# A change to a kernel

A Trainium2 kernel in raw Bass. Each change is traced through the code before it is run; then its result is given, and at the end why.

## The inputs

From the reference program:

~~~python
D_MODEL = 1024
BATCH = 1
SEQ = 256
DEPTH = 2
GRID_W = 64
CTX_LEN = 256
ROPE_THETA = 10000.0
NORM_EPS = 1e-6
SUBLN_EPS = 1e-5
LN_EPS = 1e-5
Q_BLOCK = 128
A_GROUPS = 8
A_WIDTH = D_MODEL // 2
A_GROUP_DIM = A_WIDTH // A_GROUPS
A_CHUNK = 128
B_HEADS = 4
B_HEAD_DIM = 64
B_V_DIM = 2 * B_HEAD_DIM
B_WIDTH = B_HEADS * B_V_DIM
B_QK = B_HEADS * 2 * B_HEAD_DIM
EVEN_IN = 3 * A_WIDTH + 2 * B_QK + 2 * B_WIDTH
EVEN_MIX = A_WIDTH + B_WIDTH
EVEN_SPLITS = (A_WIDTH, 2 * A_WIDTH, 3 * A_WIDTH, 3 * A_WIDTH + B_QK,
               3 * A_WIDTH + 2 * B_QK, 3 * A_WIDTH + 2 * B_QK + B_WIDTH)
C_HEADS = 8
C_NOPE = 128
C_ROPE = 64
C_V = 128
C_Q_RANK = 256
C_KV_RANK = 128
C_WIDTH = C_HEADS * C_V
ODD_IN = C_Q_RANK + C_KV_RANK + C_ROPE + C_WIDTH
ODD_SPLITS = (C_Q_RANK, C_Q_RANK + C_KV_RANK, C_Q_RANK + C_KV_RANK + C_ROPE)
N_EVEN = (DEPTH + 1) // 2
N_ODD = DEPTH // 2
F32 = jnp.float32
HEAD_DIM = 64
HEADS_A = 8
HEADS_B = 8
HEADS_C = 8
WIDTH = HEADS_A * HEAD_DIM
def setup_inputs(seed=0):
    out = dict(first_inputs(seed))
    for name, value in second_inputs(seed + 1).items():
        if name != "x":
            out[name + "_2"] = value
    return out
def setup_inputs(seed=0):
    import zlib
    import numpy as np
    out = dict(_drawn_inputs(seed))
    spreads = {}
    factors = {'norm_w': 8.0,
     'ada_b': 5.768,
     'a_bs': 8.0,
     'a_ln_w': 8.0,
     'a_ln_b': 8.0,
     'b_lq1': 8.0,
     'b_lk1': 4.053,
     'b_lq2': 189.136,
     'b_lk2': 8.0,
     'b_subln_w': 8.0,
     'c_q_norm_w': 8.0,
     'c_wq_b': 2.697,
     'c_kv_norm_w': 8.0,
     'final_w': 2.702,
     'norm_gain_2': 4.118,
     'forget_bias_2': 2.866}
    for name, (base, spread) in spreads.items():
        noise = np.random.default_rng([zlib.crc32(name.encode()), seed]).standard_normal(out[name].shape)
        drawn = base * np.exp(spread * noise) if base else spread * noise
        out[name] = __import__('jax').numpy.asarray(drawn.astype(out[name].dtype))
    for name, factor in factors.items():
        out[name] = (out[name] * factor).astype(out[name].dtype)
    return out
~~~

## The kernel

This version passes the check below. Parts that the changes do not touch are left out, as marked.

~~~python
from contextlib import ExitStack
import numpy as np
import concourse.bass as bass
import concourse.mybir as mybir
F32 = mybir.dt.float32
F32R = mybir.dt.float32r
I32 = mybir.dt.int32
ALU = mybir.AluOpType
ACT = mybir.ActivationFunctionType
AX_X = mybir.AxisListType.X
P = 128
D = 1024
KT = D // P
# ... lines 14 to 19 stand in the diff
A_WIDTH = 512
B_HEADS, B_HEAD_DIM = 4, 64
# ... lines 22 to 26 left out
QK_SCALE = 0.125
HEADS, HEAD_DIM, WIDTH = 8, 64, 512
# ... lines 29 to 33 left out
IDX_SCALE = float(HEADS) ** -0.5 * float(HEAD_DIM) ** -0.5
TOPK = 64
LAYERS_2 = 2
MASKED = -1e30
TAKEN = -3e38
NRAW, NSPLIT, NBANK = 4, 3, 3
WEL = 1024
V_C, V_CCTX, V_NORM, V_ADAB, V_FINAL, V_GAIN2, V_FGAIN2, V_SUBLN, V_QN, V_KVN, V_END = (
    0, 8, 16, 32, 80, 88, 104, 112, 113, 115, 116)
K_AXC, K_AXS, K_PRC, K_PRS, K_ID, K_MASK, K_CUM, K_END = 0, 256, 512, 768, 1024, 1152, 1408, 1664
CAUSAL, FORGET, SELECT = 0, 2, 1
BRANCH_ORDER = (CAUSAL, FORGET, SELECT)
NTRIP = 12
def constants():
    pos = np.arange(SEQ)
# ... lines 49 to 51 left out
    col = (pos % GRID_W).astype(np.float32)[:, None] * inv[None, :]
# ... lines 53 to 68 left out
PR_SHUFFLE = [(i + 8) % 16 if i < 16 else i for i in range(32)]
# ... lines 70 to 88 left out
    last = {"av": "act", "au": "act", "bv": "act", "bq": "act", "bk": "act", "az": "dve", "bz": "dve", "eout": "dve",
            "ckv": "act", "kr": "act", "cq": "act", "cz": "dve", "oout": "dve",
            "qi": "act", "q": "act", "k": "act", "v": "act", "g": "dve", "merge": "act", "out": "dve"}
# ... lines 92 to 103 left out
NADA = 3 * KT
# ... lines 105 to 130 left out
G2_OF = {(k, i): g for g, (k, i, e, c) in enumerate(G2)}
# ... lines 132 to 146 left out
AHEAD = 2
# ... lines 148 to 160 left out
L0_SPLITS = {25: [4], 26: [5, 0], 27: [6, 1], 28: [7, 2], 29: [3]}
MIX_ORDER = [i for s in sorted(L0_SPLITS) for i in L0_SPLITS[s]]
# ... lines 163 to 172 stand in the diff
MERGE_SLOT = {B2_CHUNKS.index(("branch", (2, mp))) + 2: [2 * mp, 2 * mp + 1] for mp in range(4)}
ROPES1, ROPES2 = 2 * B_HEADS + 1 + 4, 1 + 4 + 2 * 8
def h_rope_index(kind, pair):
    before = sum(BRANCH_ORDER[p // 4] != FORGET for p in range(pair))
# ... lines 177 to 258 left out
    b, pair = i // 4, i % 4
# ... lines 260 to 270 left out
def build_program(nc, t, out):
    with ExitStack() as ctx:
# ... lines 273 to 276 left out
        def sem(name):
            return ctx.enter_context(nc.semaphore(name))
        x_t = sb("x_t", [P, KT, TOK])
        h_hi, h_lo = sb("h_hi", [P, KT, TOK], F32R), sb("h_lo", [P, KT, TOK], F32R)
# ... lines 281 to 285 left out
        ones = sb("ones", [P, P])
        vec = sb("vec", [P, V_END])
# ... lines 288 to 291 left out
        scr = sb("scr", [P, 2, TOK])
# ... lines 293 to 296 left out
        rope = sb("rope", [P, 2, SEQ])
        terms2 = sb("terms2", [P, 2, SEQ])
        shuf, cosx = terms2[:, 0, :], terms2[:, 1, :]
        ntmp = sb("ntmp", [P, 4, SEQ])
        rs_v = ntmp[:, 0:2, :].rearrange("p a n -> p (a n)")
        rs_t = terms2[:, :, :].rearrange("p a n -> p (a n)")
        rs = sb("rs", [P, TOK])
        col = sb("col", [P, 4, 4])
        gain2_0 = sb("gain2_0", [P, KT])
# ... lines 306 to 342 left out
        acc_h = work[:, 9216:9728].rearrange("p (r n) -> p r n", r=2)
# ... lines 344 to 348 left out
        wf = work[:, 11904:11936].rearrange("p (i c) -> p i c", i=2)
        lf = work[:, 11936:11952].rearrange("p (i c) -> p i c", i=2)
# ... lines 351 to 356 left out
        qi_h, ki_h = x_t[:, 0:4, CTX], x_t[:, 4, CTX]
        g_hi = m_hi[:, 0:NTRIP * SEQ].rearrange("p (t n) -> p t n", t=NTRIP)
# ... lines 359 to 365 stand in the diff
        misc_split = [(misc_raw[:, :, 0:HEAD_DIM].rearrange("p k (a m) -> p k a m", a=1).broadcast_to([P, KT, 2, HEAD_DIM]),
                       *key_parts), (misc_raw[:, :, HEAD_DIM:N_SMALL], few_parts[0][:], few_parts[1][:])]
        y_tok = work[:, 0:2048].rearrange("p (i c) -> p i c", i=2)
        y_cm = work[:, 2048:4096].rearrange("p (k n) -> p k n", k=KT)
        pj, sc, tr, ac = ps("pj", [P, NBANK, 512]), ps("sc", [P, 2, 512]), ps("tr", [P, 2, 512]), ps("ac", [P, 512])
        landed = [sem(f"landed{i}") for i in range(NRAW)]
# ... lines 372 to 378 left out
        hi_done, lo_done = sem("hi_done"), sem("lo_done")
        proj_done = sem("proj_done")
        freed = {"act": sem("freed_act"), "dve": sem("freed_dve")}
        tr_done, tr_free = sem("tr_done"), sem("tr_free")
        rs_raw = sem("rs_raw")
        sq_done, sq_added = sem("sq_done"), sem("sq_added")
# ... lines 385 to 390 stand in the diff
        ln_stat, ln_rstd, ln_set = sem("ln_stat"), sem("ln_rstd"), sem("ln_set")
        sc_mix, sc_mixed = sem("sc_mix"), sem("sc_mixed")
        pr_set, m_hi_set, m_lo_set = sem("pr_set"), sem("m_hi_set"), sem("m_lo_set")
        sc_done, max_set, exp_set, prob_set = sem("sc_done"), sem("max_set"), sem("exp_set"), sem("prob_set")
        pv_done, o_set = sem("pv_done"), sem("o_set")
# ... lines 396 to 398 left out
        misc_hi, misc_lo, misc_mm, misc_set = sem("misc_hi"), sem("misc_lo"), sem("misc_mm"), sem("misc_set")
        fx_set, fe_set, lf_set = sem("fx_set"), sem("fe_set"), sem("lf_set")
        decay_hi, decay_left, decay_set = sem("decay_hi"), sem("decay_left"), sem("decay_set")
        is_done, is_relu, is_acc = sem("is_done"), sem("is_relu"), sem("is_acc")
        sc2_done, neg_set, exp2_set, prob2_set, pv2_done, o2_set = (
            sem("sc2_done"), sem("neg_set"), sem("exp2_set"), sem("prob2_set"), sem("pv2_done"), sem("o2_set"))
        og_set, g_hi_set, g_lo_set = sem("og_set"), sem("g_hi_set"), sem("g_lo_set")
        mg_set, mg_hi, mg_lo = sem("mg_set"), sem("mg_hi"), sem("mg_lo")
        y_gain, y_turned, y_act, y_dve = sem("y_gain"), sem("y_turned"), sem("y_act"), sem("y_dve")
# ... lines 408 to 413 stand in the diff
            return POS_OF_CHUNK[c] if lay is None else RB + lay * C2 + c
# ... lines 415 to 437 left out
        def freed_at(g, lay):
            groups, free = (G1, FREE1) if lay is None else (G2, FREE2)
            who = groups[g][2]
            return freed[who], (0 if lay is None else FREED1[who] + lay * FREED2[who]) + free[g]
# ... lines 442 to 533 left out
        def _(act):
            steps = [0]
            def after(ins):
                steps[0] += 1
                ins.then_inc(act_step, 1)
                act.wait_ge(act_step, steps[0])
            def split_hi(r):
                if r >= RB + LAYERS_2 * C2:
                    return
                act.wait_ge(landed[r % NRAW], 16 * (r // NRAW + 1))
                if chunk_at(r) == "ada":
                    if STREAM1[r][1] >= 2:
                        act.wait_ge(proj_done, G1_OF[("ada", STREAM1[r][1] - 2)] + 1)
                elif weight_number(r) >= NSPLIT:
                    act.wait_ge(proj_done, LAST_GROUP[weight_number(r) - NSPLIT] + 1)
                for src, hi, _ in split_pieces(r):
                    last = nc.scalar.activation(hi, src, ACT.Copy)
                last.then_inc(hi_done, 1)
            def rsqrt(use, n, count, eps):
                nc.scalar.activation(rs_v[:, 0:n], tr[:, use % 2, 0:n], ACT.Identity, bias=eps[:, 0:1],
                                     scale=1.0 / count).then_inc(tr_free, 1)
# ... lines 555 to 561 left out
            def norm_hi(u, k, cols, shift):
                act.wait_ge(n_tmp, u + 1)
                if shift is None:
                    nc.scalar.activation(h_hi[:, k, cols], ntmp[:, u % 4, :], ACT.Copy).then_inc(n_hi, 1)
                else:
                    nc.scalar.activation(h_hi[:, k, cols], ntmp[:, u % 4, :], ACT.Identity,
                                         bias=shift).then_inc(n_hi, 1)
# ... lines 569 to 574 stand in the diff
                    last = nc.scalar.activation(hi, src, ACT.Copy)
# ... lines 576 to 763 left out
            for s in range(L1_IN + L1_DRAIN):
# ... lines 765 to 789 left out
                if s in L1_PAIR:
                    for u in (2 * L1_PAIR[s], 2 * L1_PAIR[s] + 1):
# ... lines 792 to 794 left out
                        nc.scalar.activation(expd[:, u % 2, :], sc[:, u % 2, :], ACT.Exp, bias=small[:, n % 8:n % 8 + 1],
                                             accum_out=small[:, 8 + n % 8:9 + n % 8]).then_inc(exp_set, 1)
# ... lines 797 to 802 stand in the diff
                if 1 <= m < KT:
                    split_hi(POS_OF_CHUNK[C0 + L1_IN + m] + AHEAD)
                if m == MISC_M:
                    misc_split_hi(0)
            for lay in range(LAYERS_2):
                def h_evacuate(c):
                    for kind, i, _ in chunk_groups(*B2_CHUNKS[c]):
                        g = G2_OF[(kind, i)]
                        src = bank(g)[:, 0:SEQ]
                        if kind in ("y", "out"):
# ... lines 813 to 819 stand in the diff
                                dst = q_h if kind == "q" else k_h
                                nc.scalar.activation(dst[:, i % NQK, :], src, ACT.Copy, scale=scale).then_inc(freed["act"], 1)
# ... lines 822 to 825 left out
                        elif kind == "g":
                            if i >= 2:
                                act.wait_ge(*freed_at(G2_OF[("g", i - 2)], lay))
                            nc.scalar.activation(tanh[:, i % 2, 0:SEQ], src, ACT.Tanh, scale=0.5).then_inc(tanh_set, 1)
                        elif kind == "merge":
                            b, m = i
                            if m >= 4:
                                act.wait_ge(*freed_at(G2_OF[("y", (b, m - 4))], lay))
# ... lines 834 to 840 stand in the diff
                    at = TB + lay * NT2 + use
                    src = tr[:, (TB + use) % 2, :]
                    if kind == "misc":
# ... lines 844 to 849 stand in the diff
                    elif kind == "v":
                        turned(at, v_h[:, i % NQK, :], src[:, 0:SEQ])
                    else:
# ... lines 853 to 863 stand in the diff
                    while n_turn2 < NT2 and TURNS2[n_turn2][0] == s - 1:
# ... lines 865 to 867 left out
                    if t is not None:
                        act.wait_ge(pv2_done, lay * NTRIP + t + 1)
                        nc.scalar.activation(o_h[:, t, :], ac[:, SEQ * (t % 2):SEQ * (t % 2) + SEQ], ACT.Copy).then_inc(o2_set, 1)
                    if s >= 2 and s - 2 < C2 and s <= B2_IN + 1 and B2_CHUNKS[s - 2][0] == "g":
                        i = B2_CHUNKS[s - 2][1]
                        act.wait_ge(og_set, lay * NTRIP + i + 1)
# ... lines 874 to 891 stand in the diff
                        for n in (2 * m, 2 * m + 1):
                            if n >= 2:
                                act.wait_ge(is_acc, lay * 16 + 2 * (n - 1))
                            nc.scalar.activation(relu[:, n % 2, :], sc[:, n % 2, 0:384], ACT.Relu).then_inc(is_relu, 1)
# ... lines 896 to 905 left out
                                    .then_inc(exp2_set, 1)
# ... lines 907 to 912 stand in the diff
                                                 scale=vec[:, V_FGAIN2 + m - 1:V_FGAIN2 + m]).then_inc(y_gain, 1)
# ... lines 914 to 916 left out
            act.wait_ge(col_set, 3 + LAYERS_2)
# ... lines 918 to 920 left out
        def _(dve):
            steps = [0]
            def after(ins):
                steps[0] += 1
                ins.then_inc(dve_step, 1)
                dve.wait_ge(dve_step, steps[0])
            def split_lo(r):
                if r >= RB + LAYERS_2 * C2:
                    return
                dve.wait_ge(hi_done, r + 1)
                for src, hi, lo in split_pieces(r):
                    last = nc.vector.tensor_tensor(lo, src, hi.bitcast(F32), ALU.subtract)
                last.then_inc(lo_done, 1)
# ... lines 934 to 953 left out
                return newton(y, term, v)
# ... lines 955 to 968 stand in the diff
                after(column_rsqrt(y2, v, term))
# ... lines 970 to 977 left out
            def norm_tmp(u, k, cols, gain, spread):
                nc.vector.scalar_tensor_tensor(ntmp[:, u % 4, :], x_t[:, k, cols], gain, sc[:, 0, spread], ALU.mult,
                                               ALU.mult).then_inc(n_tmp, 1)
            def norm_lo(u, k, cols, shift):
                dve.wait_ge(n_hi, u + 1)
                hi = h_hi[:, k, cols].bitcast(F32)
                if shift is None:
                    nc.vector.tensor_tensor(h_lo[:, k, cols], ntmp[:, u % 4, :], hi, ALU.subtract).then_inc(n_lo, 1)
                else:
                    nc.vector.scalar_tensor_tensor(h_lo[:, k, cols], ntmp[:, u % 4, :], shift, hi, ALU.add,
                                                   ALU.subtract).then_inc(n_lo, 1)
            def rotate(src, dst, cos, sin, shuffle):
                if rotations[0]:
                    dve.wait_ge(rope_out, rotations[0])
                rotations[0] += 1
                nc.vector.tensor_tensor(cosx, src, cos, ALU.mult)
                after(nc.vector.stream_shuffle(shuf, src, shuffle))
                after(nc.vector.tensor_tensor(shuf, shuf, sin, ALU.mult))
# ... lines 996 to 1001 stand in the diff
                    last = nc.vector.tensor_tensor(lo, src, hi.bitcast(F32), ALU.subtract)
# ... lines 1003 to 1009 left out
            def ada_finish(q):
# ... lines 1011 to 1013 left out
                dst, src = mod[:, layer, m0:m0 + 2, :], bank(g)[:, 0:8].rearrange("p (e a) -> p e a", e=2)
                col = V_ADAB + NADA * layer + m0
# ... lines 1016 to 1185 left out
            for s in range(L1_IN + L1_DRAIN):
# ... lines 1187 to 1223 left out
                if s in L1_PAIR:
                    for u in (2 * L1_PAIR[s], 2 * L1_PAIR[s] + 1):
# ... lines 1226 to 1229 left out
                        after(nc.vector.reciprocal(small[:, 16 + j:17 + j], small[:, 8 + j:9 + j]))
                        nc.vector.tensor_scalar(prob[:, u % 2, :], expd[:, u % 2, :], small[:, 16 + j:17 + j], None, ALU.mult)\
# ... lines 1232 to 1237 stand in the diff
                    proj_ready(dve, g, None)
                    nc.vector.scalar_tensor_tensor(x_t[:, m - 1, LAT], bank(g)[:, LAT], mod[:, 1, 2 * KT + m - 1, 0:1],
                                                   x_t[:, m - 1, LAT], ALU.mult, ALU.add).then_inc(freed["dve"], 1)
                if m >= 2:
# ... lines 1242 to 1267 stand in the diff
                            dve.wait_ge(tanh_set, 16 + lay * NTRIP + i + 1)
                            a, b = ntmp[:, 2 * (i % 2), :], ntmp[:, 2 * (i % 2) + 1, :]
                            nc.vector.scalar_tensor_tensor(a, tanh[:, i % 2, 0:SEQ], 1.0, bank(g)[:, 0:SEQ], ALU.add,
                                                           ALU.mult).then_inc(freed["dve"], 1)
                            dve.wait_ge(*freed_at(g, lay))
                            dve.wait_ge(o2_set, lay * NTRIP + i + 1)
                            nc.vector.scalar_tensor_tensor(b, a, 0.5, o_h[:, i, :], ALU.mult, ALU.mult).then_inc(og_set, 1)
                        elif kind == "y":
# ... lines 1276 to 1278 left out
                            dst = acc_h[:, m % 2, :] if b == 0 else ntmp[:, m % 2, :]
# ... lines 1280 to 1283 left out
                            if b:
                                dve.wait_ge(*freed_at(g, lay))
                                add = nc.vector.tensor_tensor(acc_h[:, m % 2, :], acc_h[:, m % 2, :], dst, ALU.add)
                                if b == 2:
                                    add.then_inc(mg_set, 1)
                                else:
# ... lines 1290 to 1296 stand in the diff
                def index_add(n):
                    dve.wait_ge(is_relu, lay * HEADS + n + 1)
# ... lines 1299 to 1312 left out
                def head_scores(u):
                    branch = BRANCH_ORDER[u // 8]
# ... lines 1315 to 1317 left out
                    for i, (a, b) in enumerate(tile_cols):
                        bias = sel[:, a:b] if branch == SELECT else masks[i]
                        col = 2 * (u % 4) + i
                        nc.vector.tensor_tensor_reduce(neg_s[:, u % 2, a:b], sc[:, u % 2, a:b], bias, -1.0, 3e38, ALU.add,
                                                       ALU.min, small[:, col:col + 1]).then_inc(neg_set, 1)
                def head_normalise(u):
# ... lines 1324 to 1326 left out
                    for i, (a, b) in enumerate(tile_cols):
                        nc.vector.tensor_scalar(expd[:, u % 2, a:b], expd[:, u % 2, a:b], small[:, 16 + j + i:17 + j + i], None,
# ... lines 1329 to 1348 stand in the diff
                        nc.vector.tensor_tensor(g_lo[:, i, :], ntmp[:, 2 * (i % 2) + 1, :], g_hi[:, i, :].bitcast(F32),
# ... lines 1350 to 1357 stand in the diff
                    if t is not None:
                        head_scores(2 * t)
# ... lines 1360 to 1371 stand in the diff
                        for a in DECAY_ROWS:
                            last = nc.vector.tensor_scalar(lf_rows[:, :, a:a + HEADS], lf, -1.0, None, ALU.mult)
                        last.then_inc(lf_set, 1)
                        if lay == 0:
                            after(nc.vector.tensor_tensor(decay_rest[:, 0:HEADS], ident[:, 0:HEADS], ident[:, 64:64 + HEADS],
                                                          ALU.add))
# ... lines 1378 to 1383 stand in the diff
                        dve.wait_ge(tr_free, turn + 1)
                        nc.vector.tensor_tensor(decay[96:N_DECAY, :], decay_rest[96:N_DECAY, :],
                                                decay[96:N_DECAY, :].bitcast(F32), ALU.subtract).then_inc(decay_set, 1)
# ... lines 1387 to 1393 left out
                    if s == TOPK_SLOT + TOPK // 8:
# ... lines 1395 to 1401 stand in the diff
                        h_evacuate(B2_IN + m - 1)
                    if m >= 2:
# ... lines 1404 to 1409 stand in the diff
            for i in range(2):
                nc.vector.tensor_scalar(y_tok[:, i, 0:512], y_bank(i, 0), col[:, 2, i:i + 1], None, ALU.mult).then_inc(y_dve, 1)
        @block.tensor
        def _(pe):
# ... lines 1414 to 1421 left out
            def chunk_terms(kind, i, c, lay):
                wh, wl = split_views(pos(c, lay))
# ... lines 1424 to 1431 stand in the diff
                if kind == "oout":
                    return [(wh[:, k, :], wl[:, k, :], m_hi[:, SEQ * k:SEQ * k + SEQ], m_lo[:, SEQ * k:SEQ * k + SEQ])
# ... lines 1434 to 1443 left out
                if kind == "qr":
                    a = slice(2 * P, 3 * P)
                    return [(wh[:, k, a], wl[:, k, a], cqn_hi[:, k, :], cqn_lo[:, k, :]) for k in range(kt)], SEQ
# ... lines 1447 to 1453 stand in the diff
                if part[0] == 0:
                    pe.wait_ge(lo_done, pos(c, lay) + 1)
                for kind, i, _ in chunk_groups(*chunks[c]):
                    g = of[(kind, i)]
                    terms, n = chunk_terms(kind, i, c, lay)
                    kt = len(terms)
                    k0, k1 = int(part[0] * kt), int(part[1] * kt)
                    if k0 == 0:
                        group_bank_free(pe, g, lay)
                    for n_k in range(k0, k1):
                        k = order[n_k]
                        if moving is not None:
                            pe.wait_ge(moving[0], moving[1](k))
                        last = products(bank(g)[:, 0:n], terms[k], n_k == 0, n_k == kt - 1)
                    if k1 == kt:
                        last.then_inc(proj_done, 1)
# ... lines 1470 to 1481 left out
            def condition_turn(q):
                g = G1_OF[("adat", q)]
                pe.wait_ge(*freed_at(G1_OF[("ada", q)], None))
# ... lines 1485 to 1487 left out
                                               const[0:4, K_ID:K_ID + 4])
# ... lines 1489 to 1499 stand in the diff
                pe.wait_ge(col_set, s + 1)
                for i in range(nt):
                    last = nc.tensor.matmul(sc[:, 0, P * i:P * i + P], col[:, 2, i:i + 1].broadcast_to([P, P]), ident,
                                            start=True, stop=True)
                last.then_inc(rs_set, 1)
# ... lines 1505 to 1684 left out
            out_part((0, 1, 2), 4, 6)
# ... lines 1686 to 1693 stand in the diff
                        pe.wait_ge(tr_free, TB + lay * NT2 + use - 1)
                    return tr[:, (TB + use) % 2, :]
                HALVES = (slice(0, 64), slice(64, 128))
                def index_scores(m):
                    pe.wait_ge(rope_out, ROPES1 + lay * ROPES2 + m + 2)
                    if m >= 1:
                        pe.wait_ge(is_relu, lay * HEADS + 2 * m)
                    for e, rows in enumerate(HALVES):
                        nc.tensor.matmul(sc[:, e, 0:128], qi_h[rows, m, 0:P], ki_h[rows, 0:P], start=True, stop=True)
                    for e, rows in enumerate(HALVES):
# ... lines 1704 to 1710 stand in the diff
                    else:
                        pe.wait_ge(rope_out, ROPES1 + lay * ROPES2 + h_rope_index("k", pair) + 1)
                    if pair >= 1:
                        pe.wait_ge(neg_set, lay * 48 + 4 * pair)
# ... lines 1715 to 1739 left out
                    last.then_inc(pv2_done, 1)
# ... lines 1741 to 1752 stand in the diff
                for s in range(B2_IN + B2_DRAIN):
                    if s in IDX_SLOT:
                        index_scores(IDX_SLOT[s])
                    if s in PAIR_SLOT:
# ... lines 1757 to 1764 stand in the diff
                            last = nc.tensor.transpose(bank_t[:, N_FEW * i:N_FEW * i + N_FEW], misc_sb[:, P * i:P * i + P],
# ... lines 1766 to 1798 left out
                for m in range(KT):
# ... lines 1800 to 1809 stand in the diff
_INS = ['x', 'c', 'ctx', 'c_ctx', 'norm_w', 'ada_w', 'ada_b', 'even_w_in', 'a_ws', 'a_bs', 'a_ln_w', 'a_ln_b',
# ... lines 1811 to 1831 left out
~~~

## The check

Each version is built for the chip and then run in the instruction-level simulator with its race detector on. The run must end, and the outputs must be finite and agree with the reference within bounds. A version can fail by a data race, a semaphore race, a deadlock, NaN or inf, wrong values, a read of memory that it has not written, or a refusal by the build. The simulator fills memory that was never written with NaN and refuses most reads of bytes that still belong to an earlier tile.

## Change 1, to the kernel above

~~~diff
--- before.py
+++ after.py
@@ -14,6 +14,7 @@
 SEQ = 256
 TOK = 512
 LAT, CTX = slice(0, SEQ), slice(SEQ, TOK)
+NORMED, EARLY = (LAT, CTX), (CTX, LAT)
 GRID_W = 64
 NORM_EPS = 1e-6
 LN_EPS = 1e-5
@@ -163,10 +164,12 @@
 L1_FREE = L1_CHUNKS.index(("wkv", 0)) + 1
 CQ_STAT, KV_STAT = 2, 3
 MISC_M, MISC_SLOT = 4, 40
-IDX_SLOT = {3 + 2 * m: m for m in range(HEADS // 2)}
+IDX_SLOT = {5: 0, 7: 1, 9: 2, 10: 3}
 PAIR_SLOT = {11 + 3 * t: t for t in range(NTRIP)}
 TOPK_SLOT = 12
-DECAY_SLOT = 6
+DECAY_SLOT = 7
+FEW_SLOT = 3
+X_SLOT = {52 + k: k for k in range(KT)}
 DECAY_ROWS = (0, 64, 96)
 N_DECAY = 104
 B2_IN, B2_DRAIN = C2 - KT, 2
@@ -359,7 +362,7 @@
         g_lo = m_lo[:, 0:NTRIP * SEQ].rearrange("p (t n) -> p t n", t=NTRIP)
         fbias = sb("fbias", [P, LAYERS_2, HEADS])
         pick = sb("pick", [P, HEADS], F32R)
-        decay = h_hi[:, 0, CTX]
+        decays = [h_hi[:, 0, EARLY[lay]] for lay in range(LAYERS_2)]
         misc_raw = prob[:, :, :].rearrange("p a (k m) -> p (a k) m", m=P)[:, :, 0:N_SMALL]
         key_parts = [w[:, 3072:4096].rearrange("p (k a m) -> p k a m", k=KT, a=2) for w in (m_hi, m_lo)]
         few_parts = [sb("few_hi", [P, KT, N_FEW], F32R), sb("few_lo", [P, KT, N_FEW], F32R)]
@@ -385,6 +388,7 @@
         stat_mm, col_set, rs_set = sem("stat_mm"), sem("col_set"), sem("rs_set")
         n_tmp, n_hi, n_lo = sem("n_tmp"), sem("n_hi"), sem("n_lo")
         x_set = sem("x_set")
+        gain_set, early_hi, early_lo = sem("gain_set"), sem("early_hi"), sem("early_lo")
         act_step, dve_step = sem("act_step"), sem("dve_step")
         rope_in, rope_out = sem("rope_in"), sem("rope_out")
         tanh_set = sem("tanh_set")
@@ -408,6 +412,11 @@
         block = ctx.enter_context(nc.Block())
         def bank(g):
             return pj[:, g % NBANK, :]
+        def layer_gain(lay, k):
+            c = V_GAIN2 + KT * lay + k
+            return vec[:, c:c + 1] if lay else gain2_0[:, k:k + 1]
+        def square_sums(s, nt):
+            return sc[:, 1, 0:nt] if s in (2, 3) else ac[:, 0:nt]
         def y_bank(i, half):
             return (tr, sc)[half][:, i, :]
         def pos(c, lay):
@@ -569,6 +578,11 @@
             def turned(use, dst, src):
                 act.wait_ge(tr_done, use + 1)
                 nc.scalar.activation(dst, src, ACT.Copy).then_inc(tr_free, 1)
+            def early_h_hi(lay, k):
+                if k == 0 and lay == 0:
+                    act.wait_ge(gain_set, 1)
+                nc.scalar.activation(h_hi[:, k, EARLY[lay]], x_t[:, k, LAT], ACT.Copy, scale=layer_gain(lay, k))\
+                    .then_inc(early_hi, 1)
             def misc_split_hi(lay):
                 act.wait_ge(misc_in, 16 * (lay + 1))
                 for src, hi, _ in misc_split:
@@ -797,6 +811,7 @@
             for m in range(KT + 1):
                 if m >= 1:
                     act.wait_ge(*freed_at(G1_OF[("oout", m - 1)], None))
+                    early_h_hi(0, m - 1)
                     square(2, m - 1, x_t[:, m - 1, LAT], SEQ)
                     nc.scalar.activation(scr[:, (m - 1) % 2, SEQ:TOK], x_t[:, m - 1, LAT], ACT.Square,
                                          scale=vec[:, V_FINAL + m - 1:V_FINAL + m]).then_inc(sq_done, 1)
@@ -813,7 +828,7 @@
                             continue
                         proj_ready(act, g, lay)
                         if kind == "qi":
-                            h_rope_input(1 + i, 1.0, src)
+                            nc.scalar.activation(qi_h[:, i, :], src, ACT.Copy).then_inc(freed["act"], 1)
                         elif kind in ("q", "k"):
                             scale = QK_SCALE if kind == "q" else 1.0
                             if BRANCH_ORDER[i // 4] == FORGET:
@@ -834,7 +849,7 @@
                             nc.scalar.activation(gate_h[:, gate_slot(b, m), :], src, ACT.Tanh, scale=0.5)\
                                 .then_inc(freed["act"], 1)
                 def h_rope_input(i, scale, src):
-                    act.wait_ge(rope_out, ROPES1 + lay * ROPES2 + max(i - 1, 0))
+                    act.wait_ge(rope_out, ROPES1 + lay * ROPES2 + (i - 1 if i >= 7 else 0))
                     nc.scalar.activation(rope[:, i % 2, :], src, ACT.Copy, scale=scale).then_inc(freed["act"], 1)
                 def h_turned(use):
                     kind, i = TR2[use]
@@ -844,6 +859,7 @@
                         turned(at, wf, src[:, 0:2 * N_FEW].rearrange("p (i c) -> p i c", i=2))
                     elif kind == "cf":
                         act.wait_ge(tr_done, at + 1)
+                        decay = decays[lay]
                         nc.scalar.activation(decay[0:N_DECAY, :], src[0:N_DECAY, 0:SEQ], ACT.Copy).then_inc(decay_hi, 1)
                         act.wait_ge(decay_left, lay + 1)
                         nc.scalar.activation(decay[64:N_DECAY, :], decay_rest[64:N_DECAY, :], ACT.Copy).then_inc(tr_free, 1)
@@ -853,11 +869,11 @@
                         if i >= 2:
                             act.wait_ge(pv2_done, lay * NTRIP + i // 2)
                         turned(at, prob_t[:, i % 2, 0:384], src[:, 0:384])
-                for k in range(KT):
-                    norm_hi(4 * KT + lay * KT + k, k, LAT, None)
+                act.wait_ge(misc_mm, 2 * lay + 1)
+                nc.scalar.activation(ki_h, ac[:, 0:SEQ], ACT.Copy).then_inc(misc_set, 1)
+                split_hi(pos(0, lay) + AHEAD)
                 act.wait_ge(misc_mm, 2 * lay + 2)
                 act.wait_ge(rope_out, ROPES1 + lay * ROPES2)
-                nc.scalar.activation(rope[:, 0, :], ac[:, 0:SEQ], ACT.Copy).then_inc(misc_set, 1)
                 nc.scalar.activation(misc_sb, ac[0:N_FEW, SEQ:TOK], ACT.Copy).then_inc(misc_set, 1)
                 n_turn2 = 0
                 for s in range(B2_IN + B2_DRAIN):
@@ -874,18 +890,21 @@
                         nc.scalar.activation(g_hi[:, i, :], ntmp[:, 2 * (i % 2) + 1, :], ACT.Copy).then_inc(g_hi_set, 1)
                     for m in MERGE_SLOT.get(s, []):
                         act.wait_ge(mg_set, lay * KT + m + 1)
-                        nc.scalar.activation(h_hi[:, m, CTX], acc_h[:, m % 2, :], ACT.Copy, scale=0.5).then_inc(mg_hi, 1)
+                        nc.scalar.activation(h_hi[:, m, EARLY[lay]], acc_h[:, m % 2, :], ACT.Copy, scale=0.5).then_inc(mg_hi, 1)
                     if 1 <= s <= B2_IN:
                         h_evacuate(s - 1)
                     if s == MISC_SLOT and lay + 1 < LAYERS_2:
                         misc_split_hi(lay + 1)
-                    if s == 2:
+                    if s == FEW_SLOT + 1:
                         act.wait_ge(fx_set, lay + 1)
                         after(nc.scalar.activation(lfa, lf, ACT.Abs))
                         after(nc.scalar.activation(lfa, lfa, ACT.Exp, scale=-1.0))
                         nc.scalar.activation(lfa, lfa, ACT.Ln, bias=ones[:, 0:1]).then_inc(fe_set, 1)
-                    if s < B2_IN:
+                    if 1 <= s < B2_IN:
                         split_hi(pos(s, lay) + AHEAD)
+                    if s in (1, 2):
+                        for k in range(4 * (s - 1), 4 * s):
+                            norm_hi(4 * KT + lay * KT + k, k, NORMED[lay], None)
                     if s in IDX_SLOT:
                         m = IDX_SLOT[s]
                         act.wait_ge(is_done, lay * (HEADS // 2) + m + 1)
@@ -907,6 +926,8 @@
                 for m in range(KT + 1):
                     if m >= 1:
                         act.wait_ge(*freed_at(G2_OF[("out", m - 1)], lay))
+                        if lay + 1 < LAYERS_2:
+                            early_h_hi(lay + 1, m - 1)
                         square(3 + lay, m - 1, x_t[:, m - 1, LAT], SEQ).then_inc(sq_done, 1)
                         if lay == LAYERS_2 - 1:
                             nc.scalar.activation(y_cm[:, m - 1, :], x_t[:, m - 1, LAT], ACT.Copy,
@@ -955,14 +976,15 @@
             def norm_rsqrt(s, nt):
                 v, term, y = col[:, 0, 0:nt], col[:, 1, 0:nt], col[:, 2, 0:nt]
                 dve.wait_ge(stat_mm, s + 1)
-                after(nc.vector.tensor_scalar(v, ac[:, 0:nt], 1.0 / D, NORM_EPS, ALU.mult, ALU.add))
+                after(nc.vector.tensor_scalar(v, square_sums(s, nt), 1.0 / D, NORM_EPS, ALU.mult, ALU.add))
                 column_rsqrt(y, v, term).then_inc(col_set, 1)
             def two_norms_rsqrt(s, nt):
                 v, term, y = col[:, 0, 0:nt], col[:, 1, 0:nt], col[:, 2, 0:nt]
                 dve.wait_ge(stat_mm, s + 1)
-                after(nc.vector.tensor_scalar(v, ac[:, 0:nt], 1.0 / D, NORM_EPS, ALU.mult, ALU.add))
+                sums = square_sums(s, 2 * nt)
+                after(nc.vector.tensor_scalar(v, sums[:, 0:nt], 1.0 / D, NORM_EPS, ALU.mult, ALU.add))
                 after(column_rsqrt(y, v, term))
-                after(nc.vector.scalar_tensor_tensor(v, ac[:, nt:2 * nt], 1.0 / D, y, ALU.mult, ALU.mult))
+                after(nc.vector.scalar_tensor_tensor(v, sums[:, nt:2 * nt], 1.0 / D, y, ALU.mult, ALU.mult))
                 after(nc.vector.tensor_tensor(v, v, y, ALU.mult))
                 after(nc.vector.tensor_scalar(v, v, NORM_EPS, None, ALU.add))
                 y2 = col[:, 2, nt:2 * nt]
@@ -996,6 +1018,10 @@
                 nc.vector.tensor_tensor(dst, cosx, shuf, ALU.add).then_inc(rope_out, 1)
             ax_cos, ax_sin = const[:, K_AXC:K_AXC + SEQ], const[:, K_AXS:K_AXS + SEQ]
             pr_cos, pr_sin = const[:, K_PRC:K_PRC + SEQ], const[:, K_PRS:K_PRS + SEQ]
+            def early_h_lo(lay, k):
+                dve.wait_ge(early_hi, lay * KT + k + 1)
+                nc.vector.scalar_tensor_tensor(h_lo[:, k, EARLY[lay]], x_t[:, k, LAT], layer_gain(lay, k),
+                                               h_hi[:, k, EARLY[lay]].bitcast(F32), ALU.mult, ALU.subtract).then_inc(early_lo, 1)
             def misc_split_lo(lay):
                 dve.wait_ge(misc_hi, lay + 1)
                 for src, hi, lo in misc_split:
@@ -1232,6 +1258,9 @@
                             .then_inc(prob_set, 1)
                 if 1 <= s <= L1_IN:
                     split_lo(POS_OF_CHUNK[C0 + s] + AHEAD)
+            nc.vector.tensor_tensor(gain2_0[:], vec[:, V_FINAL:V_FINAL + KT], vec[:, V_GAIN2:V_GAIN2 + KT], ALU.mult)\
+                .then_inc(gain_set, 1)
+            dve.wait_ge(gain_set, 1)
             for m in range(KT + 1):
                 if m >= 1:
                     g = G1_OF[("oout", m - 1)]
@@ -1242,26 +1271,22 @@
                     add_square(2, m - 2, TOK)
                 if 1 <= m < KT:
                     split_lo(POS_OF_CHUNK[C0 + L1_IN + m] + AHEAD)
+                if m >= 1:
+                    early_h_lo(0, m - 1)
                 if m == MISC_M:
                     misc_split_lo(0)
             add_square(2, KT - 1, TOK)
-            after(nc.vector.tensor_tensor(gain2_0[:], vec[:, V_FINAL:V_FINAL + KT], vec[:, V_GAIN2:V_GAIN2 + KT], ALU.mult))
             two_norms_rsqrt(2, 2)
             tile_cols = ((0, 128), (128, 384))
             for lay in range(LAYERS_2):
                 masks = (mask[:, P:SEQ], mask)
                 def h_rotate(i, g, dst):
-                    if g is None:
-                        dve.wait_ge(misc_set, 2 * lay + 1)
-                    else:
-                        dve.wait_ge(*freed_at(g, lay))
-                    rotate(rope[:, i % 2, :], dst, pr_cos, pr_sin, PR_SHUFFLE)
+                    dve.wait_ge(*freed_at(g, lay))
+                    rotate(rope[:, i % 2, :] if i >= 5 else dst, dst, pr_cos, pr_sin, PR_SHUFFLE)
                 def h_evacuate(c):
                     for kind, i, _ in chunk_groups(*B2_CHUNKS[c]):
                         g = G2_OF[(kind, i)]
-                        if kind == "qi":
-                            h_rotate(1 + i, g, qi_h[:, i, :])
-                        elif kind in ("q", "k") and BRANCH_ORDER[i // 4] != FORGET:
+                        if kind in ("q", "k") and BRANCH_ORDER[i // 4] != FORGET:
                             h_rotate(h_rope_index(kind, i), g, (q_h if kind == "q" else k_h)[:, i % NQK, :])
                         elif kind == "g":
                             proj_ready(dve, g, lay)
@@ -1290,7 +1315,7 @@
                                     after(add)
                         elif kind == "out":
                             if lay == 0 and i == 0:
-                                dve.wait_ge(x_set, KT)
+                                dve.wait_ge(x_set, KT + 1)
                             proj_ready(dve, g, lay)
                             nc.vector.tensor_tensor(x_t[:, i, LAT], bank(g)[:, 0:SEQ], x_t[:, i, LAT], ALU.add)\
                                 .then_inc(freed["dve"], 1)
@@ -1329,20 +1354,38 @@
                                                 ALU.mult).then_inc(prob2_set, 1)
                 if lay > 0:
                     norm_rsqrt(2 + lay, 2)
-                gains = vec[:, V_GAIN2 + KT:V_GAIN2 + 2 * KT] if lay else gain2_0
+                factor = slice(0, SEQ) if lay else slice(SEQ, TOK)
+                rs_col = col[:, 2, 0:2] if lay else col[:, 2, 2:4]
+                def h_norm(k0, k1):
+                    for k in range(k0, k1):
+                        u = 4 * KT + lay * KT + k
+                        if k < KT:
+                            nc.vector.scalar_tensor_tensor(ntmp[:, u % 4, :], x_t[:, k, LAT], layer_gain(lay, k),
+                                                           sc[:, 0, factor], ALU.mult, ALU.mult).then_inc(n_tmp, 1)
+                        if k >= 1:
+                            norm_lo(u - 1, k - 1, NORMED[lay], None)
+                split_lo(pos(0, lay) + AHEAD)
                 dve.wait_ge(rs_set, 3 + lay)
-                for k in range(KT + 1):
-                    u = 4 * KT + lay * KT + k
-                    if k < KT:
-                        norm_tmp(u, k, LAT, gains[:, k:k + 1], slice(0, SEQ) if lay else slice(SEQ, TOK))
-                    if k >= 1:
-                        norm_lo(u - 1, k - 1, LAT, None)
-                if lay == 0:
-                    for k in range(KT):
+                h_norm(0, 5)
+                for s in range(B2_IN + B2_DRAIN):
+                    if s in (1, 2):
+                        split_lo(pos(s, lay) + AHEAD)
+                    if s == 1:
+                        h_norm(5, KT + 1)
+                    if s == 2:
+                        if lay == 0:
+                            nc.vector.tensor_scalar(rs[:, 0:SEQ], sc[:, 0, 0:SEQ], 1.0, None, ALU.mult).then_inc(x_set, 1)
+                        dve.wait_ge(misc_set, 2 * lay + 1)
+                        after(nc.vector.tensor_tensor(ki_h, ki_h, sc[:, 0, factor], ALU.mult))
+                        rotate(ki_h, ki_h, pr_cos, pr_sin, PR_SHUFFLE)
+                    if s in (3, 4):
+                        for i in (2 * (s - 3), 2 * (s - 3) + 1):
+                            h_rotate(1 + i, G2_OF[("qi", i)], qi_h[:, i, :])
+                    if lay == 0 and s in X_SLOT:
+                        k = X_SLOT[s]
+                        dve.wait_ge(x_set, 1)
                         nc.vector.scalar_tensor_tensor(x_t[:, k, LAT], x_t[:, k, LAT], vec[:, V_FINAL + k:V_FINAL + k + 1],
-                                                       sc[:, 0, 0:SEQ], ALU.mult, ALU.mult).then_inc(x_set, 1)
-                h_rotate(0, None, ki_h)
-                for s in range(B2_IN + B2_DRAIN):
+                                                       rs[:, 0:SEQ], ALU.mult, ALU.mult).then_inc(x_set, 1)
                     if 2 <= s <= B2_IN + 1 and B2_CHUNKS[s - 2][0] == "g":
                         i = B2_CHUNKS[s - 2][1]
                         dve.wait_ge(g_hi_set, lay * NTRIP + i + 1)
@@ -1350,8 +1393,8 @@
                                                 ALU.subtract).then_inc(g_lo_set, 1)
                     for m in MERGE_SLOT.get(s, []):
                         dve.wait_ge(mg_hi, lay * KT + m + 1)
-                        nc.vector.scalar_tensor_tensor(h_lo[:, m, CTX], acc_h[:, m % 2, :], 0.5, h_hi[:, m, CTX].bitcast(F32),
-                                                       ALU.mult, ALU.subtract).then_inc(mg_lo, 1)
+                        nc.vector.scalar_tensor_tensor(h_lo[:, m, EARLY[lay]], acc_h[:, m % 2, :], 0.5,
+                                                       h_hi[:, m, EARLY[lay]].bitcast(F32), ALU.mult, ALU.subtract).then_inc(mg_lo, 1)
                     if s - 1 in PAIR_SLOT:
                         head_normalise(2 * PAIR_SLOT[s - 1] + 1)
                     t = PAIR_SLOT.get(s)
@@ -1360,12 +1403,16 @@
                         head_scores(2 * t + 1)
                     if 1 <= s <= B2_IN:
                         h_evacuate(s - 1)
-                    if s == 1:
+                    if s == FEW_SLOT:
                         dve.wait_ge(tr_free, TB + lay * NT2 + TR2_OF[("misc", 0)] + 1)
-                        nc.vector.tensor_tensor(lf, wf[:, :, 8:16],
-                                                fbias[:, lay:lay + 1, :].broadcast_to([P, 2, HEADS]), ALU.add).then_inc(fx_set, 1)
-                        after(nc.vector.tensor_scalar(wf[:, :, 0:8], wf[:, :, 0:8], IDX_SCALE, None, ALU.mult))
-                    if s == 2:
+                        for i in range(2):
+                            last = nc.vector.scalar_tensor_tensor(lf[:, i, :], wf[:, i, 8:16], rs_col[:, i:i + 1],
+                                                                  fbias[:, lay, :], ALU.mult, ALU.add)
+                        last.then_inc(fx_set, 1)
+                        after(nc.vector.scalar_tensor_tensor(col[:, 3, 0:2], rs_col, IDX_SCALE, rs_col, ALU.mult, ALU.mult))
+                        for i in range(2):
+                            after(nc.vector.tensor_scalar(wf[:, i, 0:8], wf[:, i, 0:8], col[:, 3, i:i + 1], None, ALU.mult))
+                    if s == FEW_SLOT + 1:
                         dve.wait_ge(fe_set, lay + 1)
                         after(nc.vector.scalar_tensor_tensor(lf, lf, 0.0, lfa, ALU.min, ALU.subtract))
                         after(nc.vector.memset(lf_rows, 0.0))
@@ -1378,6 +1425,7 @@
                             after(nc.vector.tensor_tensor(pick[:], decay_rest[:, 0:HEADS], ident[:, 96:96 + HEADS], ALU.add))
                     if s == DECAY_SLOT + 1:
                         dve.wait_ge(decay_hi, lay + 1)
+                        decay = decays[lay]
                         turn = TB + lay * NT2 + TR2_OF[("cf", 0)]
                         nc.vector.tensor_tensor(decay_rest[64:N_DECAY, :], tr[64:N_DECAY, turn % 2, 0:SEQ],
                                                 decay[64:N_DECAY, :].bitcast(F32), ALU.subtract).then_inc(decay_left, 1)
@@ -1395,7 +1443,7 @@
                         selection()
                     if t is not None:
                         head_normalise(2 * t)
-                    if s < B2_IN:
+                    if 3 <= s < B2_IN:
                         split_lo(pos(s, lay) + AHEAD)
                 for m in range(KT + 1):
                     if m >= 1:
@@ -1404,6 +1452,8 @@
                         add_square(3 + lay, m - 2, SEQ)
                     if m < KT:
                         split_lo(pos(B2_IN + m, lay) + AHEAD)
+                    if m >= 1 and lay + 1 < LAYERS_2:
+                        early_h_lo(lay + 1, m - 1)
                 add_square(3 + lay, KT - 1, SEQ)
             norm_rsqrt(2 + LAYERS_2, 2)
             dve.wait_ge(col_set, 3 + LAYERS_2)
@@ -1424,8 +1474,10 @@
                 kt = wh.shape[1]
                 if kind in ("av", "au", "bv", "bq", "bk", "az", "bz", "ckv", "kr"):
                     return [(wh[:, k, :], wl[:, k, :], h_hi[:, k, :], h_lo[:, k, :]) for k in range(kt)], TOK
-                if kind in ("cq", "cz", "qi", "q", "k", "v", "g", "merge"):
+                if kind in ("cq", "cz"):
                     return [(wh[:, k, :], wl[:, k, :], h_hi[:, k, LAT], h_lo[:, k, LAT]) for k in range(kt)], SEQ
+                if kind in ("q", "k", "v", "g", "merge"):
+                    return [(wh[:, k, :], wl[:, k, :], h_hi[:, k, NORMED[lay]], h_lo[:, k, NORMED[lay]]) for k in range(kt)], SEQ
                 if kind == "eout":
                     return [(wh[:, k, :], wl[:, k, :], m_hi[:, TOK * k:TOK * k + TOK], m_lo[:, TOK * k:TOK * k + TOK])
                             for k in range(kt)], TOK
@@ -1447,7 +1499,7 @@
                 if kind == "y":
                     a = slice(P * (i[1] % 2), P * (i[1] % 2) + P)
                     return [(wh[:, k, a], wl[:, k, a], g_hi[:, 4 * i[0] + k, :], g_lo[:, 4 * i[0] + k, :]) for k in range(kt)], SEQ
-                return [(wh[:, k, :], wl[:, k, :], h_hi[:, k, CTX], h_lo[:, k, CTX]) for k in range(kt)], SEQ
+                return [(wh[:, k, :], wl[:, k, :], h_hi[:, k, EARLY[lay]], h_lo[:, k, EARLY[lay]]) for k in range(kt)], SEQ
             def project(c, lay=None, part=(0.0, 1.0), moving=None, order=range(KT)):
                 chunks = B1_CHUNKS if lay is None else B2_CHUNKS
                 of = G1_OF if lay is None else G2_OF
@@ -1489,11 +1541,12 @@
                 last.then_inc(proj_done, 1)
             def sum_squares(s, nt):
                 pe.wait_ge(sq_added, (KT - 2) * (s + 1))
+                sums = square_sums(s, nt)
                 for i in range(nt):
-                    nc.tensor.matmul(ac[:, i:i + 1], rs_t[:, P * i:P * i + P], ones[:, 0:1], start=(i == 0), stop=False)
+                    nc.tensor.matmul(sums[:, i:i + 1], rs_t[:, P * i:P * i + P], ones[:, 0:1], start=(i == 0), stop=False)
                 pe.wait_ge(sq_done, KT * (s + 1))
                 for i in range(nt):
-                    last = nc.tensor.matmul(ac[:, i:i + 1], scr[:, (KT - 1) % 2, P * i:P * i + P], ones[:, 0:1], start=False,
+                    last = nc.tensor.matmul(sums[:, i:i + 1], scr[:, (KT - 1) % 2, P * i:P * i + P], ones[:, 0:1], start=False,
                                             stop=(i == nt - 1))
                 last.then_inc(stat_mm, 1)
             def spread(s, nt):
@@ -1686,8 +1739,6 @@
             out_part((0, 1, 2), 6, KT)
             for m in range(3, KT):
                 project(C0 + L1_IN + m)
-            sum_squares(2, 4)
-            spread(2, 4)
             for lay in range(LAYERS_2):
                 def turn2_bank(use):
                     if use >= 2:
@@ -1704,7 +1755,7 @@
                         last = nc.tensor.matmul(sc[:, e, 128:384], qi_h[rows, m, P:SEQ], ki_h[rows, :], start=True, stop=True)
                     last.then_inc(is_done, 1)
                 def pair_scores(pair):
-                    forget = BRANCH_ORDER[pair // 4] == FORGET
+                    forget, decay = BRANCH_ORDER[pair // 4] == FORGET, decays[lay]
                     if forget:
                         pe.wait_ge(*freed_at(G2_OF[("k", pair)], lay))
                         pe.wait_ge(decay_set, lay + 1)
@@ -1741,12 +1792,14 @@
                 pe.wait_ge(misc_lo, lay + 1)
                 key_hi, key_lo = (w[:, 3072:4096].rearrange("p (k m) -> p k m", k=KT) for w in (m_hi, m_lo))
                 few_hi, few_lo = few_parts
-                terms = [(key_hi[:, k, :], key_lo[:, k, :], h_hi[:, k, LAT], h_lo[:, k, LAT]) for k in range(KT)]
+                moving = [(h_hi[:, k, EARLY[lay]], h_lo[:, k, EARLY[lay]]) for k in range(KT)]
+                terms = [(key_hi[:, k, :], key_lo[:, k, :], *moving[k]) for k in range(KT)]
                 for k in range(KT):
-                    pe.wait_ge(n_lo, 4 * KT + lay * KT + k + 1)
+                    pe.wait_ge(early_lo, lay * KT + k + 1)
                     last = products(ac[:, 0:SEQ], terms[k], k == 0, k == KT - 1)
                 last.then_inc(misc_mm, 1)
-                terms = [(few_hi[:, k, :], few_lo[:, k, :], h_hi[:, k, LAT], h_lo[:, k, LAT]) for k in range(KT)]
+                sum_squares(2 + lay, 2 if lay else 4)
+                terms = [(few_hi[:, k, :], few_lo[:, k, :], *moving[k]) for k in range(KT)]
                 for k in range(KT):
                     last = products(ac[0:N_FEW, SEQ:TOK], terms[k], k == 0, k == KT - 1)
                 last.then_inc(misc_mm, 1)
@@ -1757,8 +1810,14 @@
                         pair_scores(PAIR_SLOT[s])
                     if s < B2_IN:
                         kind, i = B2_CHUNKS[s]
-                        project(s, lay, moving=(g_lo_set, lambda k: lay * NTRIP + 4 * i[0] + k + 1) if kind == "branch" else None)
+                        ready = None
+                        if kind == "branch":
+                            ready = (g_lo_set, lambda k: lay * NTRIP + 4 * i[0] + k + 1)
+                        elif (kind, i) == ("q", 0):
+                            ready = (n_lo, lambda k: 4 * KT + lay * KT + k + 1)
+                        project(s, lay, moving=ready)
                     if s == 0:
+                        spread(2 + lay, 2 if lay else 4)
                         bank_t = turn2_bank(TR2_OF[("misc", 0)])
                         pe.wait_ge(misc_set, 2 * lay + 2)
                         for i in range(2):
@@ -1800,10 +1859,7 @@
                     project(B2_IN + m, lay, moving=(mg_lo, lambda k: lay * KT + k + 1) if m == 0 else None)
                     if lay == LAYERS_2 - 1 and m >= 2:
                         turn_output(m - 2)
-                if lay < LAYERS_2 - 1:
-                    sum_squares(3 + lay, 2)
-                    spread(3 + lay, 2)
-                else:
+                if lay == LAYERS_2 - 1:
                     turn_output(KT - 2)
                     sum_squares(3 + lay, 2)
                     turn_output(KT - 1)
~~~

### Trace

1. Hunks in order.
- Constants: `NORMED`/`EARLY` select LAT or CTX halves per layer; `IDX_SLOT` becomes 5, 7, 9, 10; `DECAY_SLOT` 7; `FEW_SLOT` 3; `X_SLOT` 52..59.
- Buffers and semaphores: `decays[lay]` replaces `decay`; new `gain_set`, `early_hi`, `early_lo`; `layer_gain`; `square_sums` puts norms 2 and 3 in `sc` bank 1.
- ACT: `early_h_hi` in the oout and out loops; `qi` copied straight to `qi_h`; `ki_h` copied from `ac` after `misc_mm` 2*lay+1; `norm_hi` moved to s=1, 2; later log-forget work.
- DVE: `gain2_0` computed earlier, `early_h_lo`, `h_norm` in two parts, `ki_h` scaled and rotated in place, `rs` saved, x rescaled at `X_SLOT`, `wf`/`lf` scaled by `rs_col`.
- PE: `qi` and misc products read EARLY; sum_squares sits between key and few products; spread at s=0; `n_lo` wait moved to ("q",0).

2. Early halves, layer 0. ACT waits `freed_at(oout m-1)`, then `early_h_hi(0, m-1)` writes `h_hi[:, k, CTX]`. Does an earlier matmul still read CTX? The CTX readers `ckv`/`kr` precede oout on PE, and the Trainium skill (TensorE) says matmuls complete in program order, so the freed oout group covers them. `gain2_0` is written with `gain_set`; ACT waits it at k=0, and DVE waits it too. DVE waits `early_hi` k+1, writes `h_lo`, and increments `early_lo`; PE waits `early_lo` lay*8+k+1. Counts reach 8, then 16. Closed.

3. Early halves, layer 1. In layer 0's out loop LAT is overwritten. LAT's readers are q, k, v, g and merge, all before out; out reads CTX. Layer 1 then writes its normed copy to CTX: `norm_hi` waits `n_tmp`, which follows `rs_set`, which PE issues after all layer-0 out products. Closed.

4. `decays`. The tile is h_hi row 0 of EARLY, which `qi` and few products also read. ACT writes it after `tr_done` of "cf", a PE event of slot 7. If `qi` fills chunks 0..3 (the chunk list is left out), those reads are finished. The merge write overwrites the tile at branch 2, after the FORGET scores, as its place in `BRANCH_ORDER` requires.

5. Deadlock at the start of a layer? PE: key products, `misc_mm`+1, sum_squares, few products, `misc_mm`+1, project(0), spread. project(0) needs `lo_done` of pos 0; the preceding eighth output chunk splits up to pos 1. spread needs `col_set`, from DVE after `stat_mm`, which PE has already issued.
DVE top: split_lo(pos 2) needs ACT's split_hi, issued after `misc_mm` 2*lay+1. Then `rs_set`, then `h_norm(0, 5)`: tmp 0..4 and lo 0..3, needing `n_hi` of 0..3. ACT gives those at s=1, after evacuating chunk 0 and split_hi(pos 3), which needs chunk 0 done. DVE s=1: split_lo(pos 3), then `h_norm(5, 9)` needs `norm_hi` 4..7 at ACT s=2, after split_hi(pos 4), which needs chunk 1; PE has its operands since the previous loop. No cycle.
`ntmp`: tmp 4 reuses slot 0 after lo 0 at k=1; tmp 5 reuses slot 1 after lo 1. Closed.

6. Would ("q",0) wait too early? If it were chunk 0, project would wait `n_lo` before spread. The layout of `qi` first is implied by DVE rotating `qi` 0, 1 at s=3 and 2, 3 at s=4. The defining lines are left out; the printed ones are consistent.

7. `sc` lifetimes. sum_squares(2) writes `sc[:, 1, 0:4]`; DVE reads it through `square_sums`. Earlier readers of that bank precede `sq_added`. spread then writes bank 0. DVE reads bank 0 in `h_norm`, the `rs` copy and the `ki_h` product, all before the `qi` 0 rotation. index_scores(0) overwrites both banks only after `rope_out` +2, which is that rotation. Closed. scr and `rs_t` are still held at the later sum: `rs_t` aliases `terms2`, but rotate starts after `stat_mm` was waited.

8. Rotations. ki is 1 and qi 2..5, total 21 unchanged. In place, `rotate(ki_h, ki_h, ...)` finishes both reads of src before the final add into dst, because `after` on the shuffle follows the cosine product on the same in-order engine. `h_rope_input`: index 7 waits 6, index 5's rotation; indices 5 and 6 wait the layer's base, which ends the prior layer's use. Closed.

9. Values. Layer 0 spreads four columns; 2..3 are the combined factor, since `sc[:, 0, SEQ:TOK]` already multiplied `gain2_0` in the old code. `rs_col` takes the same columns. Query scores lack one factor; `wf` gets IDX_SCALE times `rs_col` squared, one for itself and one for `qi`, which commutes with relu because it is positive. Keys are scaled before the rotation, a per-token scale that commutes with it. `lf` gets one factor before the bias. Right.

10. x rescale. `rs` is saved at s=2 with `x_set` 1; eight rescales bring 9 and out waits KT+1. Slots 52..59 must fall within the loop: q, k, v, g and qi chunks alone are 52, with merge and branch chunks after, if each is one chunk. Closed as far as printed.

11. FEW_SLOT. DVE s=3 gives `fx_set`; ACT s=4 answers `fe_set` after evacuating chunk 3; DVE s=4 rotates qi 3, freed by that evacuation, before waiting `fe_set`. `lf_set` precedes the slot-7 transform. IDX 9 and 10 adjacent: ACT n=7 needs `is_acc` 12, heads 0..5, which depend on relus of s=9. No cycle visible.

12. The `ac` bank. ACT now runs
`nc.scalar.activation(ki_h, ac[:, 0:SEQ], ACT.Copy)`
after `misc_mm` 2*lay+1, while PE goes on to `products(ac[0:N_FEW, SEQ:TOK], ...)`. Bytes are disjoint, but bank and first quadrant are shared, and no PE wait follows the copy; the Trainium skill (PSUM) says such overlap raises a collision. Between them stand sum_squares's eight (layer 1: four) small fp32 matmuls, so the copy of 256 columns tends to finish first, but that is timing, not order. Does the checked program already overlap halves of this bank? The attention output is read as `ac[:, SEQ * (t % 2):...]`, alternating halves of one bank, a layout that pays only if PE fills one half while ACT reads the other; its PE wait is left out. So this is a possible bank conflict on silicon, and whether the race check reports it is not settled by printed lines.

13. Operands: the scale and scalar pointers are [P, 1] fp32 in SBUF; each DVE instruction has at most one PSUM tensor; outputs keep old dtypes. No new tile grows SBUF. Closed.

14. Weighing. Dependencies, counts, values and waits all close. The riskiest access is the `ki_h` copy from `ac` beside the few products: its bytes are disjoint and the key group is complete at `misc_mm` 2*lay+1, yet its bank is unguarded. The forecast is a pass, with a bank conflict as the leading alternative.

Verdict before the run: it passes the check (chance of passing: 63 in 100).

### Result

The version failed with a data race.

~~~text
PsumBankConflict: PSUM bank conflict (core 0): Activation READ(ac) and the earlier PE WRITE(ac) both use PSUM bank 7, partitions 0-31, and nothing orders them: the earlier instruction is PE instruction #2355 and engine Activation is only synchronized with PE instructions through #2344.
Prior Instruction I-9843 :  PE Matmult out=[dt.float32@ac_set+256:[[512, 16], [1, 256]]] in=[dt.float32r@h_hi_set+256:[[4096, 128], [1, 256]], dt.float32r@few_lo_set:[[128, 128], [1, 16]]] start_tensor_calc=False stop_tensor_calc=False tile_size=(128, 32) tile_position=(0, 0) 
Current Instruction I-1826 : ACT Activation wait:S[misc_mm]>=1 out=[dt.float32@x_t_set+2304:[[4096, 128], [1, 256]]] in=[dt.float32@ac_set:[[512, 128], [1, 256]], 0, 1, 0] func=ActivationFunctionType.Copy  update:S[misc_set]++1
~~~

## Trying a fix

Step 12 found this: the Activation READ(ac) is the `ki_h` copy behind `misc_mm>=1`, synchronized through PE #2344; PE #2355 is a `few_lo` product in bank 7, partitions 0-31. PE needs a wait on `misc_set` before the few products; `sum_squares`, in `sc`, may overlap the copy.

~~~diff
--- before.py
+++ after.py
@@ -1800,4 +1800,5 @@
                 last.then_inc(misc_mm, 1)
                 sum_squares(2 + lay, 2 if lay else 4)
+                pe.wait_ge(misc_set, 2 * lay + 1)
                 terms = [(few_hi[:, k, :], few_lo[:, k, :], *moving[k]) for k in range(KT)]
                 for k in range(KT):
~~~

The copy raises `misc_set` to 2 * lay + 1 and needs only the key products, so the new wait orders it before the few products without a cycle. The next increment needs `misc_mm` at 2 * lay + 2, so it is ordered after this wait. No count or buffer changes. The remaining risk is a second fault that the first one hid, in the moved norms, the slot schedule or the left-out lines. Chance of passing: 77 in 100.

The patched version deadlocked.

~~~text
DeadlockException: Deadlock detected!
simulate(): machine quiescent with 23 timeline(s) still parked — deadlock:
  Core 0: ACT waits for DVE, DVE waits for ACT.
  Core 0: ACT is stuck at I-1905 (Activation, kernel.py:865): decay_left (Sem177) is 0 and must be >= 1. DVE I-4968 (TensorTensor, kernel.py:1430) would add 1, but comes 5 instructions after I-4960, where DVE is stuck; 1 more instruction would add to it.
  Core 0: DVE is stuck at I-4960 (EventSemaphore, just before kernel.py:1015): freed_act (Sem125) is 83 and must be >= 84. ACT I-1910 (Activation, kernel.py:853) would add 1, but comes 3 instructions after I-1905, where ACT is stuck; 120 more instructions would add to it.
  Core 0: PL is stuck at I-15938 (EventSemaphore, just after kernel.py:541): barrier_Pool_Activation_PE_DVE_SP_gather (Sem96) is 0 and must be >= 4. ACT I-15929
~~~

### A second try, on top of the first

The `ac` conflict is no longer reported; a deadlock it hid now shows. ACT, in the "cf" branch of `h_turned`, waits for `decay_left` 1. DVE would give it in the block `if s == DECAY_SLOT + 1:`, but stands in an earlier `h_rotate` on `freed_act` 84, which ACT gives in `h_rope_input` after that branch. Both engines are likely in s = 8: ACT runs turns of slot s - 1 before `h_evacuate(s - 1)`, while DVE runs `h_evacuate(s - 1)` before its decay block. `DECAY_SLOT = 7` makes chunk 7 the one between; it is likely a rotated q or k chunk. The checked kernel, with slot 6 and the same orders, did not block there. Slot 6 restores that pairing and still follows `lf_set` of s = 4. Moving DVE's block forward would also do, with more lines changed.

~~~diff
--- before.py
+++ after.py
@@ -168,5 +168,5 @@
 PAIR_SLOT = {11 + 3 * t: t for t in range(NTRIP)}
 TOPK_SLOT = 12
-DECAY_SLOT = 7
+DECAY_SLOT = 6
 FEW_SLOT = 3
 X_SLOT = {52 + k: k for k in range(KT)}
~~~

With slot 6, the decay handshake falls at s = 7 beside chunk 6, as in the checked kernel, so ACT gets `decay_left` before DVE needs its evacuation. DVE's s = 4 gives `lf_set` without anything from slot 6. The `decays` tile is overwritten only after the likely qi chunks 0 to 3. Risks left are the adjacent index slots 9 and 10, `X_SLOT` and later faults hidden by this stop. Chance of passing: 77 in 100.

The patched version passed the check.

The run confirms that the `ac` wait and `DECAY_SLOT = 6` together pass; the patched version was not run on a chip, and slot 6 was not tested alone. Both are cures. Given up are the overlap of the `ki_h` copy with the few products and one slot between `lf_set` and the decay turn. Moving DVE's decay block before `h_evacuate` is another place, untested. The deadlock message shows that DVE waits for an evacuation that ACT makes in `h_rope_input`, which serves only q and k chunks that are rotated. That this chunk is chunk 7, and that chunk 6 is not of that kind, rests on left-out lines.

## Why change 1 failed

Two rules decide the case. By the message and the Trainium skill on PSUM, two engines must be kept apart by bank and 32-partition quadrant, not by address. Before the change, the read of `ac[:, 0:SEQ]` stood behind `act.wait_ge(misc_mm, 2 * lay + 2)`, the increment of the last few product. The repair keeps the early copy and orders the writes after it instead.

The second fault is a circular wait: two engines that each serve the other must reach their waits in compatible order. Slot 6 had kept the decay handshake clear of it.

On a chip, overlap raises `PSUM_COLLISION` and can return wrong data, by that skill page. Whether the two overlap in time on silicon is not run.

The trace in hindsight. Step 12 found the exact pair, then step 14 set it aside: "its bytes are disjoint and the key group is complete". Disjoint bytes do not help under the PSUM rule that step 12 itself cites. Step 12 also weighed the time that the intervening small matmuls take, which it admitted is timing, and guessed from `ac[:, SEQ * (t % 2):...]` that halves of the bank may be shared across engines. That layout proves no overlap, since its ordering wait is a separate matter.

Step 5 looked for a deadlock at the start of a layer and step 11 at the few and index slots. Neither walked the two-way handshake of `decay_hi` and `decay_left` after `DECAY_SLOT` moved to 7. The printed lines show that ACT waits there before its `h_evacuate(s - 1)`, while DVE answers after its own; whether chunk 7 is rotated stands in left-out lines, so the move called for a check that step 4 did not make.

Step 14's "Dependencies, counts, values and waits all close" contradicts step 12 and passes over that handshake.

To carry over. When a change moves a PSUM read to an earlier semaphore count, list every matmul that PE issues between the old and new counts and compare banks and quadrants, not byte ranges; disjoint columns of one bank still need an ordering. When it moves a slot that holds a two-way handshake, walk both engines through that slot in program order and check every other wait between them.
